# Transformer layers with gated linear, forgetting and latent attention plus MLP

A Trainium2 kernel in Tile, and a series of changes to it. Each change is traced through the code, then its result is given.

The kernel runs its stages one after another over 1024 tokens; most matmul operands are split into a high and a low F32R part, and `mm3` adds three products of them in PSUM. Both softmax attentions, `fox` with 8 heads and `mla` with 16, go through `attend`, which walks six units of query blocks per head. In iteration n it emits `logits` of unit n, then `fill(n // 6, n % 6)`, then `expo` of unit n, `turn` of unit n - 2, which transposes the probabilities into `pth` and `ptl`, and `values` of unit n - 3 where that unit ends a group of two blocks. `fill` slips other work in between: value projections and the `mixes` loads in `fox`, the next pair's projections into `tq` in `mla`. Reads and writes of tiles are ordered by tracked dependencies in the order in which the code emits them, and a tile waits for a free slot of its tag at its first write.

## The inputs

The reference program's inputs, by name, type and shape:

~~~text
x: float32 [1, 1024, 1024]
ln1: float32 [1, 1024]
w_in: float32 [1, 1024, 2840]
w_pool: float32 [1, 4, 64, 64]
pool_scale: float32 [1, 256]
w_a_up: float32 [1, 16, 256]
b_a: float32 [1, 256]
gla_gn: float32 [1, 256]
b_f: float32 [1, 8]
w_o: float32 [1, 1024, 1024]
ln2: float32 [1, 1024]
w_gu: float32 [1, 1024, 5632]
w_down: float32 [1, 2816, 1024]
ln_f: float32 [1024]
p_2: float32 [1, 1, 1024, 256]
positions_2: int32 [1, 1024]
norm_g_2: float32 [1, 1024]
mla_w_in_2: float32 [1, 1024, 1696]
mla_q_norm_2: float32 [1, 384]
mla_w_q_b_2: float32 [1, 384, 1536]
mla_kv_norm_2: float32 [1, 256]
mla_w_kv_b_2: float32 [1, 256, 2048]
mla_w_out_2: float32 [1, 1024, 1024]
conv_w_in_2: float32 [0, 1024, 4096]
conv_w_2: float32 [0, 3, 1024]
conv_w_out_2: float32 [0, 1024, 1024]
mlstm_w_in_2: float32 [0, 1024, 8200]
mlstm_b_gates_2: float32 [0, 8]
mlstm_w_out_2: float32 [0, 2048, 1024]
ple_proj_2: float32 [1, 256, 1024]
ple_gate_2: float32 [1, 1024, 1024]
final_norm_2: float32 [1024]
~~~

## The kernel

This version passes the check below. Parts that the changes do not touch are left out, as marked.

~~~python
from contextlib import ExitStack
import numpy as np
import concourse.bass as bass
import concourse.tile as tile
from concourse import mybir
from concourse.masks import make_identity
F32 = mybir.dt.float32
F32R = mybir.dt.float32r
I32 = mybir.dt.int32
AF = mybir.ActivationFunctionType
ALU = mybir.AluOpType
AX = mybir.AxisListType
PSUM = bass.MemoryType.PSUM
DRAM = bass.MemoryType.DRAM
P = 128
T = 1024
D = 1024
EPS = 1e-6
NEG = -1.0e30
SCALE = float(np.float32(96 ** -0.5))
def f(ap):
    return ap.bitcast(F32)
class K:
    def __init__(self, tc, I, out, dbg=None, upto=99):
        self.tc, self.nc, self.I, self.out, self.dbg = tc, tc.nc, I, out, dbg or {}
        self.upto = upto
    def pool(self, name, bufs=1, space=None, side=None):
        kw = {}
        if space is not None:
            kw["space"] = space
        else:
            if side:
                kw["side"] = side
        if space is not DRAM:
            kw["reuse_waits"] = "tile"
        return self.tc.tile_pool(name=name, bufs=bufs, **kw)
    def dump(self, name, ap, dst=None):
        if name in self.dbg:
            d = self.dbg[name]
            self.nc.sync.dma_start(d if dst is None else dst(d), ap)
    def split(self, hi, lo, src, scale=None):
        nc = self.nc
        if scale is None:
            nc.scalar.copy(hi, src)
            nc.vector.tensor_tensor(lo, src, f(hi), ALU.subtract)
        else:
            nc.scalar.activation(hi, src, AF.Copy, scale=scale)
            nc.vector.scalar_tensor_tensor(lo, src, scale, f(hi), ALU.mult, ALU.subtract)
    def mm3(self, ps, lh, ll, rh, rl, first, last):
        mm = self.nc.tensor.matmul
        mm(ps, lh, rh, start=first, stop=False)
        mm(ps, lh, rl, start=False, stop=False)
        mm(ps, ll, rh, start=False, stop=last)
    def rstd(self, x, width, junk, n=1, tag="n"):
        nc = self.nc
        ss = self.sm.tile([P, 1], F32, tag="ss", name="ss")
        r = self.sm.tile([P, 1], F32, tag="rr", name="rr")
# ... lines 58 to 61 left out
    def to_T(self, h, tb, hi, lo, pp, tag="tp"):
        nc = self.nc
        c, o = tb // 4, (tb % 4) * P
        for g in range(2):
            ps = pp.tile([P, 4, P], F32, tag=tag, name="tps")
# ... lines 67 to 69 left out
    def t16(self):
        return [self.big.tile([P, 8, 512], F32R, tag="t16", name="t16") for _ in range(4)]
    def load_w(self, src, n, pool, hi_tag="whi", lo_tag="wlo", st_tag="wst", bufs=None):
        nc = self.nc
        st = self.stage.tile([P, 1024], F32, tag=st_tag, name="wst")
        nc.sync.dma_start(st[:, :n], src)
        kw = {} if bufs is None else {"bufs": bufs}
        hi = pool.tile([P, n], F32R, tag=hi_tag, name="whi", **kw)
        lo = pool.tile([P, n], F32R, tag=lo_tag, name="wlo", **kw)
        self.split(hi, lo, st[:, :n])
        return hi, lo
# ... lines 81 to 97 left out
    def consts(self, ctx):
# ... lines 99 to 105 left out
        self.ident = cp.tile([P, P], F32, tag="ident", name="ident")
        make_identity(nc, self.ident)
        self.mhalf = cp.tile([P, 8], F32, tag="mhalf", name="mhalf")
        nc.gpsimd.memset(self.mhalf, -0.5)
        self.identr = cp.tile([P, P], F32R, tag="identr", name="identr")
        self.cmask = cp.tile([P, P], F32R, tag="cmask", name="cmask")
    def load_consts(self):
        nc, I, cp = self.nc, self.I, self.cp
        def load(name, shape):
            t = cp.tile(list(shape), F32, tag=name, name=name)
            nc.sync.dma_start(t, I[name])
            return t
# ... lines 118 to 122 left out
        cm = self.stage.tile([P, 1024], F32, tag="wst", name="cm")[:, :P]
# ... lines 124 to 126 left out
    def bcast(self, pool, name, n, tag=None):
        t = pool.tile([P, n], F32, tag=tag or name, name=name)
        self.nc.sync.dma_start(t, self.I[name].to_broadcast([P, n]))
        return t
    def phase0(self):
# ... lines 132 to 136 left out
        self.qk_s = [[dp.tile([P, T], F32R, tag=f"qk{p}{j}", name=f"qk{p}{j}") for j in range(4)] for p in range(4)]
        self.aq_s = dp.tile([8, 4, T], F32R, tag="aq", name="aq")
        self.ak_s = dp.tile([8, 4, T], F32R, tag="ak", name="ak")
        self.mix_s = [[dp.tile([P, T], F32R, tag=f"mix{k}{j}", name=f"mix{k}{j}") for j in range(2)] for k in range(4)]
        with ExitStack() as ctx:
# ... lines 142 to 145 left out
            gv = gp.tile([P, 8, 256], F32, tag="gv", name="gv")
            sg = gp.tile([P, 8, 256], F32, tag="sg", name="sg")
            ff = gp.tile([8, T], F32, tag="ff", name="ff")
            ex = gp.tile([P, 8, 72], F32, tag="ex", name="ex")
            nc.gpsimd.memset(ex, 0.0)
            def unit_w(tw, u, n, w=272):
                whi = tw.tile([P, 8, w], F32R, tag="twh", name="twh")
                wlo = tw.tile([P, 8, w], F32R, tag="twl", name="twl")
                step = 1024 // n
                for k0 in range(0, 8, step):
                    m = min(step, 8 - k0)
                    st = self.stage.tile([P, 1024], F32, tag="wst", name="wst")[:, :m * n]
# ... lines 158 to 160 left out
            def unit(w, n, tb):
                return self.in_unit(pm, "mm", 5, w, n, tb)
            with ExitStack() as c2:
# ... lines 164 to 166 left out
                def load_x(tb):
                    x = xp.tile([P, 1024], F32, tag="x", name="x", bufs=4)
                    nc.sync.dma_start(x, I["x"][tb * P:(tb + 1) * P, :])
                    xs.append(x)
# ... lines 171 to 174 left out
                for tb in range(8):
# ... lines 176 to 178 left out
                    h = xp.tile([P, 1024], F32, tag="h", name="h")
# ... lines 180 to 193 left out
                self.rope_tables()
            order = list(range(14))
            ready = []
            def fetch():
                if order:
                    ready.append((order[0], self.load_w(I["win_s"][order.pop(0)], 1024, wp)))
            def proj(blk):
                if not ready:
                    fetch()
                n, w = ready.pop(0)
# ... lines 204 to 206 left out
                for c in range(2):
                    ps = pm.tile([P, 512], F32, tag="mm", name="mm")
# ... lines 209 to 212 left out
            def fox_block(n):
                p, j = n // 2, n % 2
                for c, ps in proj(6 + n):
                    th = wp.tile([P, 512], F32R, tag="fh", name="fh")
                    tl = wp.tile([P, 512], F32R, tag="fl", name="fl")
# ... lines 218 to 220 left out
            with ExitStack() as c2:
                ga = c2.enter_context(self.pool("ga"))
                pl = c2.enter_context(self.pool("pl"))
                w_a_up = ga.tile([16, 256], F32, tag="w_a_up", name="w_a_up")
                nc.sync.dma_start(w_a_up, I["w_a_up"])
                gmask = ga.tile([P, P], I32, tag="gmask", name="gmask")
                nc.sync.dma_start(gmask, I["gmask"])
                alow = ga.tile([16, T], F32, tag="alow", name="alow")
                for c in range(2):
                    ps = pt.tile([P, 4, P], F32, tag="tp", name="tps")
# ... lines 231 to 235 left out
                with self.pool("gl") as gl:
                    G = self.gla_consts(gl, gmask)
                    las = [self.gla_decay(gl, b, w_a_up, pm, alow) for b in range(2)]
                    qk = []
                    for b in range(2):
                        q = gl.tile([P, T], F32, tag="gq", name="gq", bufs=2)
                        k = gl.tile([P, T], F32, tag="gk", name="gk", bufs=2)
# ... lines 243 to 248 left out
                    wpool = pl.tile([P, 2, P], F32, tag="wpool", name="wpool")
                    nc.sync.dma_start(wpool, I["wpool"])
                    for b in range(2):
                        u = pl.tile([P, 16 + T], F32, tag="pu", name="pu", bufs=2)
# ... lines 253 to 268 left out
            self.V = vp.tile([P, 8, 8, P], F32R, tag="V", name="V")
# ... lines 270 to 278 left out
    def in_unit(self, pp, tag, bufs, w, n, tb):
        c, o = tb // 4, (tb % 4) * P
        ps = pp.tile([P, 512], F32, tag=tag, name="mm", bufs=bufs)
        for kb in range(8):
            self.mm3(ps[:, :n], self.hi[c][:, kb, o:o + P], self.lo[c][:, kb, o:o + P],
                     w[0][:, kb, :n], w[1][:, kb, :n], kb == 0, kb == 7)
        return ps
    def fox_v(self, u, tb, ps):
        pv = ps[:, :256].rearrange("p (a b) -> p a b", b=64)
        hs = slice(4 * u, 4 * u + 4)
        self.split(self.V[:, tb, hs, 0:64], self.V[:, tb, hs, 64:128], pv)
    def log_sigmoid(self, x, e, out):
        nc = self.nc
        nc.scalar.activation(e, x, AF.Abs)
        nc.scalar.activation(e, e, AF.Exp, scale=-1.0)
        nc.scalar.activation(e, e, AF.Ln, bias=1.0)
        nc.vector.scalar_tensor_tensor(out, x, 0.0, e, ALU.min, ALU.subtract)
    def fox_gate(self, gl, ff):
        nc = self.nc
        e = gl.tile([8, T], F32, tag="ffe", name="ffe")
        F = gl.tile([8, T], F32, tag="ffF", name="ffF")
# ... lines 300 to 303 left out
        fh = gl.tile([8, T], F32R, tag="ffh", name="ffh")
        fl = gl.tile([8, T], F32R, tag="ffl", name="ffl")
# ... lines 306 to 312 left out
    def gla_consts(self, gl, gmask):
        nc = self.nc
        smask = gl.tile([P, T], F32, tag="smask", name="smask")
        nc.gpsimd.memset(smask, 1.0)
        nc.gpsimd.memset(smask.rearrange("p (n c) -> p n c", c=64)[:, :, 0:1], 0.0)
        return smask, self.bcast(gl, "gla_gn", 256), gmask
    def gla_decay(self, gl, b, w_a_up, pm, alow):
        nc = self.nc
        la = gl.tile([P, T], F32, tag="la", name="la", bufs=2)
        e = gl.tile([P, T], F32, tag="ge", name="ge", bufs=2)
        for c in range(2):
            ps = pm.tile([P, 512], F32, tag="mm", name="mm")
# ... lines 325 to 328 left out
    def gla(self, gl, G, b, q, k, la, pt, gv, sg):
# ... lines 330 to 333 left out
        bc = gl.tile([P, T], F32, tag="bc", name="bc")
# ... lines 335 to 337 left out
        dec = gl.tile([P, 16], F32, tag="dec", name="dec")
        nc.scalar.activation(dec, b3[:, :, 63], AF.Exp, scale=c16)
        ki = gl.tile([P, T], F32, tag="gki", name="ki")
        qi = gl.tile([P, T], F32, tag="gqi", name="qi")
        def ex(x, sc):
            e = gl.tile([P, T], F32, tag="ge", name="ge", bufs=2)
            nc.scalar.activation(e, x, AF.Exp, scale=sc)
            return e
# ... lines 346 to 353 left out
        for hh in range(2):
            r = slice(hh * 64, hh * 64 + 64)
            at.append(gl.tile([P, 8, P], F32, tag="ge", name="at", bufs=2))
            nc.gpsimd.memset(at[hh], 0.0)
            for g in range(2):
                pa = pt.tile([P, 4, P], F32, tag="tp", name="pa")
# ... lines 360 to 365 left out
        kt = gl.tile([P, 8, P], F32, tag="kt", name="kt")
        for g in range(2):
            ps = pt.tile([P, 4, P], F32, tag="tp", name="tps")
# ... lines 369 to 373 left out
        S = []
        for t in ("gqi", "gki"):
            S.append(gl.tile([P, 8, P], F32, tag=t, name="gS"))
            nc.gpsimd.memset(S[-1], 0.0)
        for g in range(2):
            pk = [pt.tile([P, 4, P], F32, tag="tp", name="pk") for _ in range(2)]
# ... lines 380 to 394 left out
        mh = gl.tile([P, T], F32R, tag="la", name="mh", bufs=2)
        ml = gl.tile([P, T], F32R, tag="bc", name="ml")
        os = []
        for g in range(2):
            gs = slice(g * 4, g * 4 + 4)
            po = pt.tile([P, 4, P], F32, tag="tp", name="po")
# ... lines 401 to 412 left out
            o = gl.tile([P, 4, P], F32, tag="go", name="go", bufs=2)
            sq = gl.tile([P, 4, P], F32, tag="gsq", name="gsq")
            ss = self.sm.tile([P, 8], F32, tag="gss", name="gss")
            rr = self.sm.tile([P, 8], F32, tag="grr", name="grr")
# ... lines 417 to 428 left out
        for g in range(2):
            o = os[g]
            ps = pt.tile([P, 4, P], F32, tag="tp", name="tps")
# ... lines 432 to 438 left out
    def pool_mix(self, gl, wp, pm, b, u, wpool):
        nc = self.nc
        s = gl.tile([P, 16 + T], F32, tag="ps", name="ps")
        s2 = gl.tile([P, 16 + T], F32, tag="ps2", name="ps2")
        def add(o, a, c, w, r=slice(0, P)):
            nc.gpsimd.tensor_tensor(o[r, 16:], a[r, 16:], c[r, 16 - w:16 - w + T], ALU.add)
# ... lines 445 to 454 left out
        d0 = gl.tile([P, 16], F32, tag="pd0", name="pd0")
# ... lines 456 to 461 left out
        wh = gl.tile([P, P], F32R, tag="pwh", name="pwh")
        wl = gl.tile([P, P], F32R, tag="pwl", name="pwl")
        self.split(wh, wl, wpool[:, b, :])
        for c in range(2):
            cs = slice(c * 512, c * 512 + 512)
            dh = wp.tile([P, 512], F32R, tag="fh", name="pdh")
            dl = wp.tile([P, 512], F32R, tag="fl", name="pdl")
            self.split(dh, dl, u[:, 16 + c * 512:16 + c * 512 + 512])
            ps = pm.tile([P, 512], F32, tag="mm", name="mm")
            self.mm3(ps, wh, wl, dh, dl, True, True)
            mh = wp.tile([P, 512], F32R, tag="fh", name="pmh")
            ml = wp.tile([P, 512], F32R, tag="fl", name="pml")
            self.split(mh, ml, ps, self.pool_scale[:, b:b + 1])
            nc.scalar.dma_start(f(self.mix_s[b][0])[:, cs], f(mh))
            nc.scalar.dma_start(f(self.mix_s[b][1])[:, cs], f(ml))
    def attend(self, ap, pp, heads, npt, fill=None, lead=2, vlag=1,
               order=((0, 1), (6,), (7,), (2, 3), (4,), (5,))):
        nc = self.nc
        H, tiles, probs = {}, {}, {}
        lastg = order[-1][0] // 2
        def head(h):
            if h < len(heads) and h not in H:
                H[h] = heads[h]()
            return H.get(h)
        def logits(h, u):
            qk, V, og, r0, l, done = head(h)
            S = pp.tile([P, 1024], F32, tag="S", name="S", bufs=2)
            res = []
            for i in u:
                n = (i + 1) * P
                o = 512 * (i % 2) if len(u) == 2 else P if i == 4 else 0
                qk(i, S, o)
                m = self.sm.tile([P, 1], F32, tag="m", name="m", bufs=8)
                nc.vector.tensor_reduce(m, S[:, o:o + n], axis=AX.X, op=ALU.max, negate=True)
                res.append((S[:, o:o + n], m, l[:, i:i + 1]))
            if u == order[4]:
                head(h + 1)
            return res
        def expo(h, u, res):
            Pt = ap.tile([P, 1024], F32, tag="P", name="P", bufs=lead + 1)
            for i, (S, m, l) in zip(u, res):
                o = 512 * (i % 2) if len(u) == 2 else 0
                nc.scalar.activation(Pt[:, o:o + (i + 1) * P], S, AF.Exp, bias=m, accum_out=l)
            probs[h, u] = Pt
        def pv_tiles(h, g):
            if (h, g) not in tiles:
                tiles[h, g] = [(ap.tile([P, 8, P], F32R, tag="pth", name="pth", bufs=npt),
                                ap.tile([P, 8, P], F32R, tag="ptl", name="ptl", bufs=npt))
                               for _ in range((2 * g + 5) // 4)]
            return tiles[h, g]
        def turn(h, u):
# ... lines 513 to 515 left out
            last = 2 * g + 1
            if len(u) == 2:
                blk = [(i, j) for j in range(last + 1) for i in u if j <= i]
            else:
                blk = [(u[0], j) for j in range(u[0] + 1)]
            for b0 in range(0, len(blk), 4):
                bl = blk[b0:b0 + 4]
                ps = pp.tile([P, 4, P], F32, tag="tp", name="tps", bufs=4)
                for s, (i, j) in enumerate(bl):
                    o = 512 * (i % 2) if len(u) == 2 else 0
                    nc.tensor.transpose(ps[:, s, :], Pt[:, o + j * P:o + (j + 1) * P], self.ident)
                w = len(bl)
                if len(u) == 2:
                    th, tl = tt[0]
                    self.split(th[:, b0:b0 + w, :], tl[:, b0:b0 + w, :], ps[:, :w, :])
# ... lines 531 to 540 left out
        def values(h, g):
            qk, V, og, r0, l, done = H[h]
            t_ = tiles.pop((h, g))
            O = pp.tile([P, 512], F32, tag="tp", name="O", bufs=4)[:, :256]
            last = 2 * g + 1
            for j in range(last + 1):
# ... lines 547 to 549 left out
                for k in range(2):
                    nc.tensor.matmul(O[:, c], v, t_[j // 4][k][:, s, :].rearrange("p a b -> p (a b)"),
                                     start=(j == 0 and k == 0), stop=(j == last and k == 1))
            t = ap.tile([64, 256], F32, tag="ot", name="ot", bufs=1)
            nc.scalar.copy(t, O[64:P, :])
            nc.vector.tensor_tensor(og()[r0:r0 + 64, g * 256:(g + 1) * 256], O[0:64, :], t, ALU.add)
            if g == lastg and done is not None:
                done()
        units = [(h, u) for h in range(len(heads)) for u in order]
        for n in range(len(units) + lead + vlag):
            if n < len(units):
                e = logits(*units[n])
                if fill is not None:
                    fill(n // 6, n % 6)
                expo(*units[n], e)
            if 0 <= n - lead < len(units):
                turn(*units[n - lead])
            if 0 <= n - lead - vlag < len(units):
                h, u = units[n - lead - vlag]
                if u[-1] % 2:
                    values(h, u[-1] // 2)
    def spans(self, n, o):
        e = 512 - o % 512
        return [(0, min(n, e))] + ([(e, n)] if n > e else [])
    def recip_rows(self, ap, pp, l, name):
        nc = self.nc
        rl = self.sm.tile([P, 16], F32, tag="rl", name="rl")
        nc.vector.reciprocal(rl, l.rearrange("p a b -> p (a b)"))
        ps = pp.tile([P, 4, P], F32, tag="tp", name="tps", bufs=4)
        nc.tensor.transpose(ps[:16, 0, :], rl, self.ident)
        rt = self.sm.tile([16, P], F32, tag="rt", name="rt", bufs=2)
        nc.scalar.copy(rt, ps[:16, 0, :])
        d = self.dp.tile([2, T], F32, tag=name, name=name)
        nc.scalar.dma_start(d.rearrange("a (i p) -> (a i) p", p=P), rt)
        rb = ap.tile([P, T], F32, tag="rb", name="rb", bufs=1)
# ... lines 585 to 587 left out
    def recip_psum(self, ap, pp, l):
        nc = self.nc
        rl = self.sm.tile([P, 2, 8], F32, tag="rl", name="rl")
        nc.vector.reciprocal(rl.rearrange("p a b -> p (a b)"), l.rearrange("p a b -> p (a b)"))
        rw = ap.tile([P, T], F32, tag="rb", name="rw", bufs=1)
# ... lines 593 to 595 left out
        ps = pp.tile([P, 1024], F32, tag="S", name="S", bufs=2)
# ... lines 597 to 599 left out
    def fox(self):
        nc = self.nc
        late = []
        def mixes():
            mx = self.t16()
            self.mh, self.ml = [mx[0], mx[2]], [mx[1], mx[3]]
            for k in range(4):
                for c in range(2):
                    nc.sync.dma_start(f(self.mh[c])[:, k, :], f(self.mix_s[k][0])[:, c * 512:c * 512 + 512])
                    nc.sync.dma_start(f(self.ml[c])[:, k, :], f(self.mix_s[k][1])[:, c * 512:c * 512 + 512])
        with ExitStack() as ctx:
            ap = ctx.enter_context(self.pool("fa", bufs=2))
            pp = ctx.enter_context(self.pool("fps", space=PSUM))
            pairs = {}
            def head(h):
                p, hh = h // 2, h % 2
                if hh == 0:
                    pairs[p] = (ap.tile([P, T], F32, tag="og", name="og"),
                                self.sm.tile([P, 2, 8], F32, tag="l", name="l", bufs=2))
                og, l = pairs[p]
                qh_s, ql_s, kh_s, kl_s = [f(t) for t in self.qk_s[p]]
                r = slice(hh * 64, hh * 64 + 64)
                Q1 = ap.tile([P, T], F32R, tag="Q1", name="Q1")
                K1 = ap.tile([P, T], F32R, tag="K1", name="K1")
                Q2 = ap.tile([68, T], F32R, tag="Q2", name="Q2")
                K2 = ap.tile([68, T], F32R, tag="K2", name="K2")
                for dst, src in ((Q1[0:64], qh_s[r]), (Q1[64:P], qh_s[r]), (K1[0:64], kh_s[r]),
                                 (K1[64:P], kl_s[r]), (Q2[0:64], ql_s[r]), (K2[0:64], kh_s[r]),
                                 (Q2[64:68], f(self.aq_s)[h]), (K2[64:68], f(self.ak_s)[h])):
                    self.last = nc.sync.dma_start(f(dst), src)
                def qk(i, S, o):
                    n = (i + 1) * P
                    qs = slice(i * P, n)
                    for a, b in self.spans(n, o):
                        diag = b == n
                        nc.tensor.matmul(S[:, o + a:o + b], Q1[:, qs], K1[:, a:b], start=True, stop=False)
                        nc.tensor.matmul(S[:, o + a:o + b], Q2[:, qs], K2[:, a:b], start=False, stop=not diag)
                        if diag:
                            nc.tensor.matmul(S[:, o + i * P:o + n], self.identr, self.cmask, start=False, stop=True)
                def done():
                    if p < 3:
                        rb = self.recip_rows(ap, pp, l, f"frl{p}")
                        nc.gpsimd.tensor_tensor(og, og, rb, ALU.mult)
                    else:
                        rb = self.recip_psum(ap, pp, l)
                    def out():
                        for c in range(2):
                            cs = slice(c * 512, c * 512 + 512)
                            if p == 3:
                                nc.vector.tensor_tensor(og[:, cs], og[:, cs], rb[:, cs], ALU.mult)
                            self.split(self.mh[c][:, 4 + p, :], self.ml[c][:, 4 + p, :], og[:, cs])
                    if p == 0:
                        late.append(out)
                    else:
                        out()
                return qk, (lambda j: self.V[:, j, h, :]), (lambda: og), hh * 64, l[:, hh, :], done if hh else None
            def fill(h, k):
                n = 6 * h + k
                if n < 24 and n % 3 == 1:
                    tb = n // 3
                    self.fox_v(1, tb, self.in_unit(pp, "tp", 4, self.vw, 256, tb))
                if n == 24:
                    with self.tc.issue_after(self.last.ins):
                        mixes()
                    for o in late:
                        o()
            self.attend(ap, pp, [(lambda h=h: head(h)) for h in range(8)], 3, fill,
                        order=((4,), (5,), (6,), (2, 3), (7,), (0, 1)))
        self.vw_cm.close()
        self.v_cm.close()
        for c in range(2):
            self.dump("mixh", f(self.mh[c]).rearrange("p a b -> p (a b)"), lambda d: d[c])
            self.dump("mixl", f(self.ml[c]).rearrange("p a b -> p (a b)"), lambda d: d[c])
    def norm_T(self, x, g, pool, tb, hi, lo, pp, keep=None):
        nc = self.nc
        h = pool.tile([P, D], F32, tag="h", name="h", bufs=1) if keep is None else keep
        if keep is None:
            r = self.rstd(x, D, h)
        else:
            j = pool.tile([P, D], F32, tag="h", name="h", bufs=1)
            r = self.rstd(x, D, j)
        if g is None:
            nc.vector.tensor_scalar(h, x, r, None, ALU.mult)
        else:
            nc.vector.scalar_tensor_tensor(h, x, r, g, ALU.mult, ALU.mult)
        if hi is not None:
            self.to_T(h, tb, hi, lo, pp)
    def token_major(self, pm, lh, ll, wh, wl, tb, sl, ks):
        c, o = tb // 4, (tb % 4) * P
        ps = pm.tile([P, 512], F32, tag="mm", name="mm")
# ... lines 690 to 693 left out
    def norm_h(self, x, g, pool):
        h = pool.tile([P, D], F32, tag="h", name="h")
        r = self.rstd(x, D, h)
        self.nc.vector.scalar_tensor_tensor(h, x, r, g, ALU.mult, ALU.mult)
        return h
    def fetch(self):
        if self.order:
            w = self.load_w(self.order.pop(0), 1024, self.wg)
            self.ready.append([t.rearrange("p (a b) -> p a b", b=P) for t in w])
    def feature_major(self, w, hi, lo, c):
        ps = self.pm.tile([P, 512], F32, tag="mm", name="mm")
        for kb in range(8):
            self.mm3(ps, w[0][:, kb, :], w[1][:, kb, :], hi[c][:, kb, :], lo[c][:, kb, :], kb == 0, kb == 7)
        return ps
    def by_k(self, tiles, lh, ll, wh, wl):
        pss = [self.pm.tile([P, 512], F32, tag="mm", name="mm") for _ in tiles]
# ... lines 710 to 715 left out
    def proj_o(self):
# ... lines 717 to 724 left out
        self.wg = self.wg_cm.enter_context(self.pool("wg", bufs=2, side="right"))
        self.order = [I["w_gu"][n] for n in range(44)]
        if self.upto > 4:
            self.order += [I["mla_z"][n] for n in range(8)]
        self.ready = []
        mh, ml = self.mh, self.ml
        halves = [slice(0, 512), slice(512, 1024)]
        with ExitStack() as ctx:
            wp = ctx.enter_context(self.pool("wo"))
            slots = [[wp.tile([P, D], F32R, tag=f"w{n}{j}", name=f"wo{n}{j}") for j in range(2)] for n in range(8)]
            w = [slots[n] for n in (7, 6, 0, 1, 2, 3, 4, 5)]
            for k in range(8):
                st = self.stage.tile([P, 1024], F32, tag="wst", name="wst")
# ... lines 738 to 741 left out
            g2 = hp.tile([P, D], F32, tag="gain", name="gain", bufs=1)
# ... lines 743 to 745 left out
            def add(tb, sl, ps):
                nc.vector.tensor_tensor(x1[tb][:, sl], x1[tb][:, sl], ps, ALU.add)
            def out(tb):
                for sl in halves:
                    add(tb, sl, self.token_major(pm, mh, ml, wh, wl, tb, sl, range(8)))
            h, h2h, h2l = {}, [], []
            def norm(*tbs):
                for tb in tbs:
                    h[tb] = self.norm_h(x1[tb], g2, hp)
            def turn(*tbs):
                for tb in tbs:
                    if tb % 4 == 0:
                        h2h.append(self.big.tile([P, 8, 512], F32R, tag="t16", name="t16"))
                        h2l.append(self.big.tile([P, 8, 512], F32R, tag="t16", name="t16"))
                    self.to_T(h.pop(tb), tb, h2h, h2l, pt)
# ... lines 761 to 794 left out
    def xz(self):
        return [self.xp.tile([P, D], F32, tag=f"x{n}", name=f"x{n}") for n in range(8)]
    def mlp(self):
# ... lines 798 to 801 left out
        with ExitStack() as ctx:
# ... lines 803 to 806 left out
            for gi, fs in enumerate(groups):
                ah, al, dh, dl = {}, {}, {}, {}
                last = gi == len(groups) - 1
                for fb in fs:
                    sg = [None, None]
                    ah[fb] = ap.tile([P, T], F32R, tag="ah", name="ah")
                    al[fb] = ap.tile([P, T], F32R, tag="al", name="al")
                    def gate(c, ps):
                        sg[c] = tp.tile([P, 512], F32, tag="sg", name="sg")
                        nc.scalar.activation(sg[c], ps, AF.Silu)
                    def up(c, ps):
                        cs = slice(c * 512, c * 512 + 512)
                        nc.vector.tensor_tensor(sg[c], ps, sg[c], ALU.mult)
                        self.split(ah[fb][:, cs], al[fb][:, cs], sg[c])
# ... lines 821 to 834 left out
                if last and self.upto > 3:
                    self.fetch()
                    self.x3_s = self.dp.tile([8, P, D], F32, tag="x3", name="x3")
# ... lines 838 to 842 left out
                    def norm_f(tb):
                        x = x1[tb]
                        if tb % 3 == 2:
                            h = hp.tile([P, D], F32, tag="h", name="h")
                        else:
                            h = self.stage.tile([P, D], F32, tag="wst", name="h")
# ... lines 849 to 852 left out
                    def norm_g(tb):
                        r = self.rstd(x1[tb], D, hs[tb])
                        nc.gpsimd.tensor_tensor(hs[tb], x1[tb], gn, ALU.mult)
                        nc.scalar.activation(hs[tb], hs[tb], AF.Copy, scale=r)
                    def turn(tb):
                        self.to_T(hs[tb], tb, *self.h3, self.pt)
                    stages = (norm_f, norm_g, turn)
                for tb in range(8):
                    ts = slice(tb * P, tb * P + P)
                    for e in range(2):
                        sl = slice(e * 512, e * 512 + 512)
                        ps = pm.tile([P, 512], F32, tag="mm", name="mm")
# ... lines 865 to 868 left out
                        nc.vector.tensor_tensor(x, x, ps, ALU.add)
                    if last and self.upto > 3:
                        for lag, st in enumerate(stages):
                            if tb >= lag:
                                st(tb - lag)
                if last and self.upto > 3:
                    for tb in range(8, 10):
                        for lag, st in enumerate(stages):
# ... lines 877 to 884 left out
    def rope_tables(self):
        nc, I, dp = self.nc, self.I, self.dp
        self.cs_s = [dp.tile([16, T], F32, tag=f"cs{j}", name=f"cs{j}") for j in range(2)]
        self.ck = [self.cp.tile([P, 8, 16], F32, tag=f"ck{j}", name=f"ck{j}") for j in range(2)]
        self.qr_s = dp.tile([2, 16, 40, T], F32R, tag="qr", name="qr")
        N = 256
        M = 12582912.0
# ... lines 892 to 894 left out
        V = nc.vector
        with self.pool("rope") as rp:
            def t(n, dt=F32):
                return rp.tile([P, N], dt, tag=n, name=n)
# ... lines 899 to 921 left out
            qm = rp.tile([8, T], F32, tag="qm", name="qm")
            nc.sync.dma_start(qm, I["qmask"])
            qmr = rp.tile([8, T], F32R, tag="qmr", name="qmr")
# ... lines 925 to 927 left out
    def latent(self, pm, tag_kw, w, k0, n, c):
        ps = pm.tile([P, 512], F32, **{"tag": "mm", "name": "mm", **tag_kw})
# ... lines 930 to 935 left out
    def mla(self):
# ... lines 937 to 941 left out
        cqh = self.cqh = cq.tile([P, 5, T], F32R, tag="cqh", name="cqh")
        cql = self.cql = cq.tile([P, 5, T], F32R, tag="cql", name="cql")
        def gate(p, w, c):
            nc.scalar.activation(zs[p][:, c * 512:c * 512 + 512], self.feature_major(w, hi, lo, c), AF.Silu)
        def gates(p):
            w = self.ready.pop(0)
            for c in range(2):
                gate(p, w, c)
            self.fetch()
        def unit_w(pool, name, n):
            w = [pool.tile([P, 8, n], F32R, tag=t, name=t) for t in (name + "h", name + "l")]
            step = 1024 // n
            for k0 in range(0, 8, step):
                m = min(step, 8 - k0)
                st = self.stage.tile([P, 1024], F32, tag="wst", name="wst")[:, :m * n]
# ... lines 957 to 960 left out
        def unit(w, n, tb):
            c, o = tb // 4, (tb % 4) * P
            ps = pm.tile([P, 512], F32, tag="mm", name="mm")
# ... lines 964 to 967 left out
        def turn(u, tb, k0, n):
            ts = slice(tb * P, tb * P + P)
            ps = pt.tile([P, 4, P], F32, tag="tp", name="tps")
            for k in range(n):
                nc.tensor.transpose(ps[:, k, :], u[:, k * P:(k + 1) * P], self.ident)
            self.split(cqh[:, k0:k0 + n, ts], cql[:, k0:k0 + n, ts], ps[:, :n, :])
        def latents(um, w, n, d, g, k0, keep=None):
            late = None
            for tb in range(8):
                ps = unit(w, n, tb)
                u = um.tile([P, d], F32, tag="u", name="u")
                r = self.rstd(ps[:, :d], d, u)
                nc.vector.scalar_tensor_tensor(u, ps[:, :d], r, g, ALU.mult, ALU.mult)
                if keep is not None:
                    nc.vector.tensor_copy(keep[:, tb, :], ps[:, d:n])
                if late is not None:
                    turn(*late)
                late = u, tb, k0, d // P
# ... lines 986 to 988 left out
        ct, st = [rot.tile([P, T], F32, tag=t, name=t) for t in ("ct", "st")]
        with self.pool("um0", bufs=3) as um, self.pool("uw0") as up:
            gq = um.tile([P, 384], F32, tag="gq", name="gq", bufs=1)
# ... lines 992 to 1003 left out
        with self.pool("qrp", bufs=2) as rp:
            self.rope_q(rp, ct, st, lambda n: gates(2 + n // 2) if n % 2 == 0 else None)
        rot_cm.close()
        ctx = self.ctx3 = ExitStack()
        fp = ctx.enter_context(self.pool("lf", bufs=1))
        weights = {}
        def weight(p):
            weights[p] = (self.load_w(I["w_q_n"][p], 384, fp, "wqh", "wql"),
                          self.load_w(I["w_k"][p], 256, fp, "wkh", "wkl"))
        tq = [fp.tile([P, T], F32R, tag=t, name=t) for t in ("tqh", "tql", "tkh", "tkl")]
        with ExitStack() as c2:
# ... lines 1015 to 1023 left out
            kst = self.stage.tile([P, 1024], F32, tag="wst", name="kst")
            kr = kst[:, 0:256].rearrange("p (a b) -> p a b", b=32)
            gk = um.tile([P, 256], F32, tag="gk", name="gk", bufs=1)
# ... lines 1027 to 1030 left out
        Kh = [kp.tile([104, T], F32R, tag=f"Kh{i}", name=f"Kh{i}") for i in range(2)]
        Kl = [kp.tile([96, T], F32R, tag=f"Kl{i}", name=f"Kl{i}") for i in range(2)]
        ap = ctx.enter_context(self.pool("la", bufs=2))
        def project(p, q, c, pm, kw):
            cs = slice(c * 512, c * 512 + 512)
            if q:
                self.split(tq[0][:, cs], tq[1][:, cs], self.latent(pm, kw, weights[p][0], 0, 3, c), SCALE)
            else:
                self.split(tq[2][:, cs], tq[3][:, cs], self.latent(pm, kw, weights[p][1], 3, 2, c))
        def load_v(p):
            return self.load_w(I["w_v"][p // 2], 512, ap, "wvh", "wvl", bufs=1)
        def value_tiles():
            return [ap.tile([P, 8, 2, P], F32R, tag="Vt", name="Vt", bufs=3) for _ in range(2)]
        def values(Vt, tb, w, pm, kw):
            ts = slice(tb * P, tb * P + P)
            ps = pm.tile([P, 512], F32, **{"tag": "mm", "name": "mm", **kw})
# ... lines 1047 to 1064 left out
        for c in range(2):
            ps = pt.tile([P, 4, P], F32, tag="tp", name="tps")
# ... lines 1067 to 1072 left out
        km = self.stage.tile([P, 1024], F32, tag="wst", name="km")[:8, :]
# ... lines 1074 to 1080 left out
        with ExitStack() as c2:
            pp = c2.enter_context(self.pool("lps", space=PSUM))
            pairs, one = {}, {"tag": "tp", "bufs": 4}
            def pair(p):
# ... lines 1085 to 1088 left out
                l = self.sm.tile([P, 2, 8], F32, tag="l", name="l", bufs=2)
                pairs[p] = tq, pairs["V"][p % 2], l, []
            def fill(h, k):
                p = h // 2 + 1
                if p > 7:
                    return
                if h % 2 and k < 4:
                    project(p, k // 2 == 0, k % 2, pp, one)
                if p % 2 == 0:
                    n = h % 2 * 6 + k
                    if n == 3:
                        pairs["next"] = value_tiles()
                    for tb in {3: (0, 1), 4: (2,), 5: (3,), 10: (4, 5), 11: (6, 7)}.get(n, ()):
                        values(pairs["next"], tb, pairs["wv"], pp, one)
            def head(h):
                p, hh = h // 2, h % 2
                if hh == 0:
                    pair(p)
                tt, Vt, l, ogs = pairs[p]
                Qh = ap.tile([104, T], F32R, tag="Qh", name="Qh")
                Ql = ap.tile([96, T], F32R, tag="Ql", name="Ql")
                nc.sync.dma_start(f(Qh)[64:104, :], f(self.qr_s)[0, h])
                nc.sync.dma_start(f(Ql)[64:96, :], f(self.qr_s)[1, h, 0:32])
                kh, kl = Kh[hh], Kl[hh]
                for dst, src in zip((Qh, Ql, kh, kl), tt):
                    last = nc.sync.dma_start(f(dst)[0:64, :], f(src)[hh * 64:hh * 64 + 64, :])
                with self.tc.issue_after(last.ins):
                    if hh == 1 and p < 7:
                        weight(p + 1)
                    if hh == 0 and p % 2 and p < 7:
                        pairs["wv"] = load_v(p + 1)
                def og():
                    if not ogs:
                        ogs.append(ap.tile([P, T], F32, tag="og", name="og"))
                    return ogs[0]
                def qk(i, S, o):
                    n = (i + 1) * P
                    qs = slice(i * P, n)
                    for a, b in self.spans(n, o):
                        mm, So = nc.tensor.matmul, S[:, o + a:o + b]
                        mm(So, Qh[:, qs], kh[:, a:b], start=True, stop=False)
                        mm(So, Qh[:96, qs], kl[:, a:b], start=False, stop=False)
                        mm(So, Ql[:, qs], kh[:96, a:b], start=False, stop=True)
                def done():
                    if p < 7:
                        rb = self.recip_rows(ap, pp, l, f"mrl{p}")
                        nc.gpsimd.tensor_tensor(og(), og(), rb, ALU.mult)
                        nc.gpsimd.tensor_tensor(self.zs[p], self.zs[p], og(), ALU.mult)
                    else:
                        rb = self.recip_psum(ap, pp, l)
                        for c in range(2):
                            cs = slice(c * 512, c * 512 + 512)
                            nc.gpsimd.tensor_tensor(self.zs[p][:, cs], self.zs[p][:, cs], og()[:, cs], ALU.mult)
                            nc.vector.tensor_tensor(self.zs[p][:, cs], self.zs[p][:, cs], rb[:, cs], ALU.mult)
                return qk, (lambda j: Vt[:, j, hh, :]), og, hh * 64, l[:, hh, :], done if hh else None
            self.attend(ap, pp, [(lambda h=h: head(h)) for h in range(16)], 2, fill)
    def rope_q(self, rp, ct, st, between):
        nc, I = self.nc, self.I
        for g in range(2):
            w = [self.load_w(I["w_q_r"][2 * g + j], 384, rp, f"wq{j}h", f"wq{j}l", bufs=1) for j in range(2)]
            for c in range(2):
                cs = slice(c * 512, c * 512 + 512)
                a1, b1, a2, b2 = [rp.tile([P, 512], F32, tag=n, name=n, bufs=1) for n in ("a1", "b1", "a2", "b2")]
# ... lines 1152 to 1160 left out
                for r0, x in ((0, a1), (16, b1)):
                    th = rp.tile([P, 512], F32R, tag="rh", name="rh")
                    tl = rp.tile([P, 512], F32R, tag="rl", name="rl")
# ... lines 1164 to 1166 left out
    def tail(self):
# ... lines 1168 to 1172 left out
        with ExitStack() as ctx:
# ... lines 1174 to 1177 left out
            def weights(name):
                w = []
                for k, n in enumerate((3, 4, 5, 0, 1, 2, 6, 7)):
                    w.append(self.load_w(I[name][k], D, wp, f"w{n}h", f"w{n}l"))
                return [a[0] for a in w], [a[1] for a in w]
            def t4(n):
                return tp.tile([P, D], F32, tag=("t2h", "t2l", "t3h")[n], name=f"t{n}")
            self.ple_s = self.dp.tile([8, P, D], F32, tag="ples", name="ples")
# ... lines 1186 to 1188 left out
            for e, sl in enumerate(halves):
                pw = [self.load_w(I["ple_proj"][k][:, sl], 512, tp, f"t{k}h", f"t{k}l") for k in range(2)]
                for tb in range(8):
                    ts = slice(tb * P, tb * P + P)
                    ps = pm.tile([P, 512], F32, tag="mm", name="mm")
                    for k in range(2):
                        self.mm3(ps, pT[k][0][:, ts], pT[k][1][:, ts], pw[k][0], pw[k][1], k == 0, k == 1)
                    t = tp.tile([P, 512], F32, tag="po", name="po", bufs=4)
# ... lines 1197 to 1209 left out
            def add(tb, sl, ps):
                nc.vector.tensor_tensor(x4[tb][:, sl], x4[tb][:, sl], ps, ALU.add)
            def norm(*tbs):
                for tb in tbs:
                    h[tb] = t4(tb % 3)
                    r = self.rstd(x4[tb], D, h[tb])
                    nc.vector.tensor_scalar(h[tb], x4[tb], r, None, ALU.mult)
            def turn(*tbs):
                for tb in tbs:
                    if tb % 4 == 0:
                        hh.append(self.big.tile([P, 8, 512], F32R, tag="t16", name="t16"))
                        hl.append(self.big.tile([P, 8, 512], F32R, tag="t16", name="t16"))
                    self.to_T(h.pop(tb), tb, hh, hl, pt)
            def group(tbs):
                tiles = [(tb, sl) for tb in tbs for sl in halves]
                for (tb, sl), ps in zip(tiles, self.by_k(tiles, oh, ol, wh, wl)):
                    add(tb, sl, ps)
# ... lines 1227 to 1239 left out
            else:
                wh, wl = weights("ple_gate")
                gf = tp.tile([P, D], F32, tag="t3l", name="gain")
                nc.sync.dma_start(gf, I["final_norm"].to_broadcast([P, D]))
                pls = {}
                def ple(tb):
                    pls[tb] = [tp.tile([P, 512], F32, tag=f"t{tb % 2}{j}", name="pl") for j in "hl"]
                    for j, sl in enumerate(halves):
                        nc.sync.dma_start(pls[tb][j], self.ple_s[tb][:, sl])
                def gate(tb, sl, ps):
                    g = tp.tile([P, 512], F32, tag="po", name="g", bufs=4)
                    nc.scalar.activation(g, ps, AF.Sigmoid)
                    nc.vector.tensor_tensor(g, g, pls[tb][sl.start // 512], ALU.mult)
                    nc.vector.tensor_tensor(x4[tb][:, sl], x4[tb][:, sl], g, ALU.add)
                def last(tb):
                    x, j = x4[tb], t4(tb % 3)
                    r = self.rstd(x, D, j)
                    nc.vector.scalar_tensor_tensor(x, x, r, gf, ALU.mult, ALU.mult)
                    nc.sync.dma_start(self.out[tb * P:(tb + 1) * P, :], x)
# ... lines 1259 to 1263 left out
                for (tb, sl), ps in zip(tiles, pss):
                    gate(tb, sl, ps)
                    if sl.start > 0 and tb + 2 < 8:
                        ple(tb + 2)
                for tb in range(3, 8):
# ... lines 1269 to 1281 left out
    def open_big(self):
        self.big_cm = ExitStack()
        self.big = self.big_cm.enter_context(self.pool("big", bufs=4, side="right"))
def blocks(w, cols):
    kb = w.shape[0] // P
    return np.ascontiguousarray(w[:, cols].reshape(kb, P, len(cols)).transpose(1, 0, 2).reshape(P, -1))
def prep(inputs):
    g = {k: np.asarray(v) for k, v in inputs.items()}
    A = {}
# ... lines 1291 to 1345 left out
    A["pos"] = np.concatenate([np.tile(pos, (16, 1)), np.repeat(pos.T, 16, axis=1)], axis=1)
    fr = np.float32(10000.0) ** (-np.arange(0, 32, 2, dtype=np.float32) / np.float32(32))
    A["inv"] = np.concatenate([np.repeat(fr[:, None], 8, 0) @ np.ones((1, P), np.float32),
                               np.tile(fr[None, :], (P, 8))], axis=1).astype(np.float32)
# ... lines 1350 to 1359 left out
def kernel(**inputs):
# ... lines 1361 to 1364 left out
    for name, a in prep(inputs).items():
        arrays[f"in_{name}_dram"] = a
        I[name] = nc.dram_tensor(f"in_{name}_dram", a.shape, mybir.dt.from_np(a.dtype), kind="ExternalInput").ap()
    out = nc.dram_tensor("out_0_dram", (T, D), F32, kind="ExternalOutput").ap()
# ... lines 1369 to 1373 left out
~~~

## The check

Each version is built for the chip and then run in the instruction-level simulator with its race detector on. The run must end, and the outputs must be finite and agree with the reference within bounds. A version can fail by a data race (a PSUM bank conflict among them), a semaphore race, a deadlock, NaN or inf, wrong values, a read of memory that it has not written, or a refusal by the build. The simulator fills memory that was never written with NaN and refuses most reads of bytes that still belong to an earlier tile. Tile gives a tile its slot at its first write; tiles of one tag take their slots in the order in which the code first writes them, while other ready work may be reordered; a deadlock over slots is found when the kernel is built.

## Change 1, to the kernel above

~~~diff
--- before.py
+++ after.py
@@ -494,7 +494,7 @@
                 m = self.sm.tile([P, 1], F32, tag="m", name="m", bufs=8)
                 nc.vector.tensor_reduce(m, S[:, o:o + n], axis=AX.X, op=ALU.max, negate=True)
                 res.append((S[:, o:o + n], m, l[:, i:i + 1]))
-            if u == order[4]:
+            if u[-1] == 6:
                 head(h + 1)
             return res
         def expo(h, u, res):
@@ -553,9 +553,9 @@
             t = ap.tile([64, 256], F32, tag="ot", name="ot", bufs=1)
             nc.scalar.copy(t, O[64:P, :])
             nc.vector.tensor_tensor(og()[r0:r0 + 64, g * 256:(g + 1) * 256], O[0:64, :], t, ALU.add)
-            if g == lastg and done is not None:
+            if g == 3 and done is not None:
                 done()
-        units = [(h, u) for h in range(len(heads)) for u in order]
+        units = [(h, u) for h in range(len(heads)) for u in ((0, 1), (2, 3), (4,), (5,), (6,), (7,))]
         for n in range(len(units) + lead + vlag):
             if n < len(units):
                 e = logits(*units[n])
~~~

Both calls of `attend` now walk the units in ascending order, with `head(h + 1)` called at the unit ending in 6 and `done` called after `values` for group 3. Two things are to be checked: whether `head(h + 1)` in `mla` comes after every `project` call that writes the `tq` rows it reads, and whether the `pth` and `ptl` slots can always be released for the next group.

In the new `units` list `(6,)` has index 4, so `head(h + 1)` is emitted by `logits` where `n % 6` is 4. `fill(n // 6, n % 6)` comes after `logits`, and for odd `h` it emits `project` at `k` 0 and 1 for queries, 2 and 3 for keys. All four writes of `tq` precede the copies in `head`, which wait for them as tracked dependencies. An odd head copies its rows at index 4 of the even head, before the next `project`.

A group takes `(2 * g + 5) // 4` tiles, that is 1, 1, 2 and 2, within `npt` of 2 in `mla` and 3 in `fox`. A group's first `turn` and the preceding group's `values` share an iteration. That `turn` fills at most two `tp` tiles and `O` is the third of 4, so the matmuls of `values` wait for no split of the new group; they read written tiles and release them.

In `fox`, `done` for pair 0 falls at n = 14 and for pair 1 at n = 26, either side of `n == 24`, as `late` needs.

Verdict: it passes the check.

Result: the version passed the check.

## Change 2, on top of change 1

~~~diff
--- before.py
+++ after.py
@@ -474,11 +474,9 @@
             self.split(mh, ml, ps, self.pool_scale[:, b:b + 1])
             nc.scalar.dma_start(f(self.mix_s[b][0])[:, cs], f(mh))
             nc.scalar.dma_start(f(self.mix_s[b][1])[:, cs], f(ml))
-    def attend(self, ap, pp, heads, npt, fill=None, lead=2, vlag=1,
-               order=((0, 1), (6,), (7,), (2, 3), (4,), (5,))):
+    def attend(self, ap, pp, heads, npt, fill=None, lead=2, vlag=1):
         nc = self.nc
         H, tiles, probs = {}, {}, {}
-        lastg = order[-1][0] // 2
         def head(h):
             if h < len(heads) and h not in H:
                 H[h] = heads[h]()
@@ -648,7 +646,7 @@
                             if p == 3:
                                 nc.vector.tensor_tensor(og[:, cs], og[:, cs], rb[:, cs], ALU.mult)
                             self.split(self.mh[c][:, 4 + p, :], self.ml[c][:, 4 + p, :], og[:, cs])
-                    if p == 0:
+                    if p < 2:
                         late.append(out)
                     else:
                         out()
@@ -663,8 +661,7 @@
                         mixes()
                     for o in late:
                         o()
-            self.attend(ap, pp, [(lambda h=h: head(h)) for h in range(8)], 3, fill,
-                        order=((4,), (5,), (6,), (2, 3), (7,), (0, 1)))
+            self.attend(ap, pp, [(lambda h=h: head(h)) for h in range(8)], 3, fill)
         self.vw_cm.close()
         self.v_cm.close()
         for c in range(2):
~~~

The `order` parameter and `lastg` leave `attend`, `fox` stops passing an order, and `done` in `fox` appends `out` to `late` for pairs 0 and 1 instead of pair 0 alone. Two things are to be checked: whether no remaining line of `attend` needs `order` or `lastg`, and whether each `out` in `late` is appended before `fill` runs that list at `n == 24`.

In the version it starts from, `logits` tests `u[-1] == 6`, `values` tests `g == 3`, and `units` names its tuples itself. Among the printed lines of `attend` only `lastg = order[-1][0] // 2` still reads `order`, and it leaves together with the parameter; `mla` never passed one. The first place holds.

Pair 0 ends with unit 11, whose `values` is emitted at n = 14, so its `out` is in `late` when `fill` reaches `n == 24`. Pair 1 ends with head 3, whose `(7,)` is unit 23; `values(3, 3)` and `done` follow at n = 26. The list has been run two iterations earlier, and `n == 24` is met once, so this `out` is never called.

`mixes` loads blocks 0 to 3 of the four `t16` tiles, and the other `out` calls write blocks 4, 6 and 7. Block 5 of `self.mh` and `self.ml` stays unwritten, yet `proj_o` passes `range(8)` to `token_major`. That reads bytes left by the slot's earlier `t16` tile, which the simulator refuses; a chip would add stale data into the projection.

Verdict: it reads memory that it has not written, or goes out of bounds.

Result: the version read memory that it had not written, or went out of bounds.

~~~text
RuntimeError: Attempt to read data for sbuf tensor t16_3667 (id: 399) accessed memory that's potentially conflicting with
  - t16_78 (line 71, 
~~~

## Change 3, to the kernel above

~~~diff
--- before.py
+++ after.py
@@ -494,7 +494,7 @@
                 m = self.sm.tile([P, 1], F32, tag="m", name="m", bufs=8)
                 nc.vector.tensor_reduce(m, S[:, o:o + n], axis=AX.X, op=ALU.max, negate=True)
                 res.append((S[:, o:o + n], m, l[:, i:i + 1]))
-            if u == order[4]:
+            if u[-1] == 6:
                 head(h + 1)
             return res
         def expo(h, u, res):
~~~

The call of `head(h + 1)` in `logits` now happens at the unit ending in 6 instead of at `order[4]`, while both callers keep their own orders. Two things are to be checked: whether the `Q1`, `K1`, `Q2` and `K2` slots in `fox` suffice for that point of its order, and whether all four `project` calls for the next pair precede the `tq` reads in `mla`.

`Q1`, `K1`, `Q2` and `K2` come from pool `fa` with `bufs=2`, and `(6,)` has index 2 in the order of `fox`. When `head(h + 1)` is emitted there, head h - 1 had its last `qk` at index 5 of its own units, earlier in the code. Two slots cover heads h and h + 1, and the loads wait for the old matmuls. The first place holds.

In `mla` the default order has `(6,)` at index 1. For odd `h`, `logits` at `n % 6` equal to 1 emits `head(h + 1)` before `fill(h, 1)`. Only `project` with `k` 0 stands before it, and that writes columns 0 to 511 of `tq[0]` and `tq[1]`.

The copies into `Qh` and `Ql` thus take columns 512 to 1023 from the previous pair, and `kh` and `kl` take all their projected rows from it. The `project` calls at `k` 1 to 3 are ordered after these reads, and `H` prevents a second load. Heads 2, 4, up to 14 form finite logits from mixed pairs, so the output values are wrong.

Verdict: it gives wrong values.

Result: the version gave wrong values.

~~~text
output 0 (1, 1024, 1024): relative error 8.928e-01 (under 2e-2 is asked for); farthest at (0, 971, 230): -0.10471157729625702 for -5.141119003295898
~~~

## Change 4, to the kernel above

~~~diff
--- before.py
+++ after.py
@@ -663,8 +663,7 @@
                         mixes()
                     for o in late:
                         o()
-            self.attend(ap, pp, [(lambda h=h: head(h)) for h in range(8)], 3, fill,
-                        order=((4,), (5,), (6,), (2, 3), (7,), (0, 1)))
+            self.attend(ap, pp, [(lambda h=h: head(h)) for h in range(8)], 3, fill)
         self.vw_cm.close()
         self.v_cm.close()
         for c in range(2):
~~~

The call of `attend` in `fox` drops its own order, so `fox` uses the default one, which starts with `(0, 1)` and ends with `(5,)`. Two things are to be checked: whether `done` runs only after every group of the head has written `og` and `l`, and whether three `pth` and `ptl` slots suffice for the groups live together in that order.

The default order ends with `(5,)`, so `lastg` is 5 // 2 = 2. `values` runs for units ending in 1, 7, 3 and 5, that is groups 0, 3, 1 and 2, and group 2 comes last, at n = 6h + 8. By then all four 256-column parts of `og` are written, and the last `expo` of the head, which fills `l`, was emitted at n = 6h + 5. The even head of the pair ended six iterations earlier. Pair 0 reaches `done` at n = 14 and waits in `late`; pair 1 does so at n = 26, after `mixes` has set `self.mh` at n = 24. Pair 2 first writes `og` at n = 27, after the deferred read.

The groups take 1, 2, 1 and 2 tiles of each tag in that order. A group's first `turn` is emitted just before the preceding group's `values` in one iteration, so only neighbours overlap, and each neighbouring sum, the next head's group 0 included, is 3. The group before those was read by `values` in an earlier iteration, so three slots suffice.

Verdict: it passes the check.

Result: the version passed the check.

## Change 5, to the kernel above

~~~diff
--- before.py
+++ after.py
@@ -648,7 +648,7 @@
                             if p == 3:
                                 nc.vector.tensor_tensor(og[:, cs], og[:, cs], rb[:, cs], ALU.mult)
                             self.split(self.mh[c][:, 4 + p, :], self.ml[c][:, 4 + p, :], og[:, cs])
-                    if p == 0:
+                    if p < 2:
                         late.append(out)
                     else:
                         out()
~~~

In `fox`, `done` now appends `out` to `late` for pairs 0 and 1, where before only pair 0 was deferred. Two things are to be checked: whether the `og` tile that a deferred `out` reads keeps its contents until it runs, and whether the `out` of pair 1 is in `late` when `fill` runs that list at `n == 24`.

`og` has two slots in pool `fa`. Pair 0's product with `rb` is formed inside `done`, so its deferred `out` reads `og` alone; `out` reads `rb` only where `p == 3`. Pair 2 takes that slot at its first `values`, for unit 25 at n = 28, after the list runs at n = 24. The contents hold for pair 0.

The order in `fox` ends with `(0, 1)`, so `lastg` is 0. Head 1 reaches that group's `values` at n = 11 + 3 = 14, and head 3 at n = 23 + 3 = 26. `fill` goes through `late` only at `n == 24`, when it contains pair 0's `out` alone. Pair 1's `out` is appended two iterations later and never called.

Blocks 0 to 3 of the new `t16` tiles come from `mixes`, and blocks 4, 6 and 7 from the `out` calls that do run. `proj_o` hands `mh` and `ml` with `range(8)` to `token_major`, so block 5 is read holding what an earlier `t16` tile left. The simulator refuses that read; a chip would use stale numbers.

Verdict: it reads memory that it has not written, or goes out of bounds.

Result: the version read memory that it had not written, or went out of bounds.

~~~text
RuntimeError: Attempt to read data for sbuf tensor t16_3669 (id: 399) accessed memory that's potentially conflicting with
  - t16_78 (line 71, 
~~~
